# A change to a kernel

A Trainium2 kernel in raw Bass. Each change is traced through the code before it is run; then its result is given, and at the end why.

## The inputs

From the reference program:

~~~python
D_MODEL = 1024
BATCH = 1
SEQ = 256
DEPTH = 1
MLA_HEADS = 8
MLA_NOPE = 64
MLA_ROPE = 32
MLA_QK = MLA_NOPE + MLA_ROPE
MLA_V = 64
MLA_W = MLA_HEADS * MLA_V
MLA_Q_RANK = 256
MLA_KV_RANK = 128
ROPE_THETA = 10000.0
Q_BLOCK = 128
RWKV_HEADS = 8
RWKV_N = 64
RWKV_W = RWKV_HEADS * RWKV_N
DECAY_LORA = 64
AAA_LORA = 64
GATE_LORA = 128
MIX_W = MLA_W + RWKV_W
MLA_IN = MLA_Q_RANK + MLA_KV_RANK + MLA_ROPE
RWKV_IN = 3 * RWKV_W + DECAY_LORA + AAA_LORA + GATE_LORA
IN_W = MLA_IN + RWKV_IN
N_GROUPS = 4
EXPERTS_PER_GROUP = 8
N_EXPERTS = N_GROUPS * EXPERTS_PER_GROUP
TOP_K = 2
D_EXPERT = 256
NORM_EPS = 1e-6
LNX_EPS = 64e-5
DEPTH_2 = 2
D_PLE = 256
D_POOL = 512
D_CONV = D_MODEL - D_POOL
POOL_WINDOWS = (2, 4, 8, 16)
N_POOL_GROUPS = len(POOL_WINDOWS)
POOL_GROUP_DIM = D_POOL // N_POOL_GROUPS
CONV_WIDTH = 31
D_IN_PROJ = D_POOL + 2 * D_CONV
D_FF_DENSE = 2816
N_EXPERTS_2 = 8
D_FF_EXPERT = 3584
N_DENSE = (DEPTH_2 + 1) // 2
N_MOE = DEPTH_2 // 2
LN_EPS = 1e-5
def setup_inputs(seed=0):
    out = dict(first_inputs(seed))
    for name, value in second_inputs(seed + 1).items():
        if name != "x":
            out[name + "_2"] = value
    return out
def setup_inputs(seed=0):
    import zlib
    import numpy as np
    out = dict(_drawn_inputs(seed))
    spreads = {}
    factors = {'g_cq': 39.512,
     'rw_k_k': 44.671,
     'rw_k_a': 3.895,
     'rw_lnx_g': 7.944,
     'rw_lnx_b': 34.814,
     'b_group': 39.959,
     'b_expert': 22.173,
     'pool_scale_2': 5.848,
     'conv_b_2': 6.229,
     'conv_ln_g_2': 21.887,
     'conv_ln_b_2': 24.998,
     'g_kn': 16.512,
     'g_ckv': 3.293,
     'g_qn': 3.153,
     'g_mla_out': 6.902,
     'g_ffn': 4.526}
    for name, (base, spread) in spreads.items():
        noise = np.random.default_rng([zlib.crc32(name.encode()), seed]).standard_normal(out[name].shape)
        drawn = base * np.exp(spread * noise) if base else spread * noise
        out[name] = __import__('jax').numpy.asarray(drawn.astype(out[name].dtype))
    for name, factor in factors.items():
        out[name] = (out[name] * factor).astype(out[name].dtype)
    return out
~~~

## The kernel

This version passes the check below. Parts that the changes do not touch are left out, as marked.

~~~python
from contextlib import ExitStack
import numpy as np
import concourse.bass as bass
from concourse import mybir
F32 = mybir.dt.float32
I32 = mybir.dt.int32
U32 = mybir.dt.uint32
ALU = mybir.AluOpType
ACT = mybir.ActivationFunctionType
AX_X = mybir.AxisListType.X
RMAX = bass.bass_isa.ReduceOp.max
P = 128
D = 1024
S = 256
TT = S // P
KD = D // P
# ... lines 17 to 37 left out
D_POOL, D_CONV, CW = 512, 512, 31
IN2 = D_POOL + 2 * D_CONV
NPC = D_POOL // P
WINDOWS = (2, 4, 8, 16)
# ... lines 42 to 48 left out
ROWS = {}
# ... lines 50 to 52 left out
    ROWS[_name] = _at
    _at += _n
NROWS = _at
# ... lines 56 to 73 left out
    def raise_by(self, instruction, name):
        self.raised += 1
        assert self.value[name] == self.raised, (name, self.raised)
        instruction.then_inc(self.sem, 1)
# ... lines 78 to 113 left out
STEPS = {
# ... lines 115 to 129 left out
    "act_front": [
# ... lines 131 to 137 left out
        "y std 1",
    ],
    "dve_front": [
        "x var", "rs diag", *(f"xT {k}" for k in range(8)), "cols", "c var", "c normed", "cT", "mixed r", "qk var 0",
        "qk read 0", "qk 0", "kk", "qk var 1", "qk read 1", "qk 1", "kk var", "mixed low", "kk rec", "kk normed", "cum", "max 1",
        "max 0", "less own", "pT1", "den rec", "mixed v", "tilde", "mla", "mla mixed", "masked 0 0", "masked 0 1", "masked 1 0",
        "masked 1 1", "low 0 0", "low 0 1",
        "invT 0 0", "inv 0 0", "low 1 0", "invT 0 1", "inv 0 1", "low 1 1", "mla var", "bonus rows", "inv 1 0", "inv 1 1", "invT 1 0", "invT 1 1", "inv 2 0", "inv 2 1", "invT 2 0", "invT 2 1", "bonus",
        "inv 3 0", "inv 3 1", "invT 3 0", "invT 3 1", "inv 4 0", "inv 4 1", "invT 4 0", "invT 4 1", "invT 5 0", "invT 5 1", "u 0", "u0", "state 0", "u 1", "y 0", "state 1", "u 2", "y 1", "state 2",
        "y centred 0", "u 3", "y 2", "y var 0", "y gated 0", "y 3", "y centred 1", "mixT 0", "y var 1", "y gated 1",
# ... lines 148 to 155 left out
    "moe1_act": [
        "squares 0", "std 0", "xT 0", "xT 1", "squares 1", "xT 3", "std 1", "exp",
    ],
    "moe1_dve": [
# ... lines 160 to 166 stand in the diff
        "conv in 1 0", "conv in 1 1", "conv in 1 2", "conv 3 1", "pool 1", "conv sum 1", "conv squares 1", "mix 1",
        "xT ffn 1 0", "xT ffn 1 1", "xT ffn 1 2", "xT ffn 1 3", "logits", "places", "pT 1", "ple 1", "xT ple 1 0",
        "xT ple 1 1", "ple gate 1 0 0", "xT ple 1 2", "xT ple 1 3", "ple gate 1 0 1", "ple gate 1 1 0", "ple gate 1 1 1",
# ... lines 170 to 188 stand in the diff
    "dense_pe": dense_pe_steps(),
    "dense_act": dense_act_steps(),
    "dense_dve": dense_dve_steps(),
}
def build(nc, x, positions, g_mix, w_in, g_cq, w_uq, g_ckv, w_uk, w_uv, g_qn, g_kn, g_mla_out, rw_mu, rw_w0, rw_w2,
# ... lines 194 to 197 left out
    with ExitStack() as ctx:
# ... lines 199 to 205 left out
        x_sb = sb("x_sb", [P, TT, D])
        xn = sb("xn", [P, TT, D])
        xT = sb("xT", [P, KD, S])
        work = sb("work", [P, 14368])
        c_sb = sb("c_sb", [P, TT, C_W])
        ident = sb("ident", [P, P])
        ones = sb("ones", [P, P])
        before = sb("before", [P, P])
        iota = sb("iota", [P, P])
# ... lines 215 to 218 left out
        cols = sb("cols", [P, NROWS])
# ... lines 220 to 225 left out
        ps = ctx.enter_context(nc.psum_tensor("ps", [P, 8, 512], F32))
        def cut(base, at, *shape):
            n = int(np.prod(shape))
            v = base[:, at:at + n]
            names = "abcde"[:len(shape)]
            if len(shape) == 1:
                return v
            return v.rearrange(f"p ({' '.join(names)}) -> p {' '.join(names)}", **dict(zip(names[1:], shape[1:])))
        def spread(v, axis, n):
            v = v.unsqueeze(axis)
            return v.to_broadcast([*v.shape[:axis], n, *v.shape[axis + 1:]])
# ... lines 237 to 311 left out
        mean, var = tiny(16), tiny(16)
# ... lines 313 to 316 left out
        pool_step, act_step, dve_step = sem("pool_step"), sem("act_step"), sem("dve_step")
# ... lines 318 to 357 left out
        w_both = cut(rtr, 0, KD, 8 + E1)
        b_both = cut(rtr, KD * (8 + E1), 8 + E1)
        w_router = cut(rtr, (KD + 1) * (8 + E1), KD, E2)
# ... lines 361 to 366 stand in the diff
        yv = cut(work, 5432, NPC, S)
        sv = cut(work, 6456, NPC, S)
        mT = cut(work, 7480, KD, S)
        TILE, TAPS, WX = P // 4, CW // 4 + 1, S + CW - 3
        tap_w = cut(xn[:, :, :].rearrange("p t n -> p (t n)"), 0, 4, TAPS, 2, TILE)
        by_tap = cut(work, 7480, 2, 4, WX)
        quarter = cut(small, 340, TILE)
        mean_b = cut(work, 9528, S)
        rstd_b = cut(work, 9784, S)
        lnp = cut(work, 10040, 4, D)
        c_flat = c_sb[:, :, :].rearrange("p t n -> p (t n)")
        conv_rows = cut(c_flat, 0, L2, P)
        cw = cut(c_flat, 2 * P, CW, NPC)
        rc = cut(c_flat, 2 * P + CW * NPC, NPC, 16)
# ... lines 381 to 401 left out
        ld_rtr, ld_conv, ld_pool, ld_lnp, ld_p = sem("ld_rtr"), sem("ld_conv"), sem("ld_pool"), sem("ld_lnp"), sem("ld_p")
# ... lines 403 to 406 left out
        q_sel, q_gath, q_xg, q_scT, q_silu, q_hid, q_hT, q_hTs, q_yg, q_scat, q_add, q_turn = (
            sem("q_" + n) for n in ("sel", "gathered", "xg", "scT", "silu", "hidden", "hT", "hTs", "yg", "scattered", "added",
# ... lines 409 to 413 left out
        e_sel, e_gath, e_xg, e_scT, e_turn, e_silu, e_hid, e_hT, e_hTs, e_yg, e_scat, e_add = (
            sem("e_" + n) for n in ("sel", "gathered", "xg", "scT", "turned", "silu", "hidden", "hT", "hTs", "yg", "scattered", "added"))
        run_rows, run_silu, run_hid, run_hTd, run_hTs, run_sel_w, run_sel, run_gath, run_xg, run_scT, run_y, run_scat, run_add = (
            sem("run_" + n) for n in ("rows", "silu", "hidden", "hT", "hTs", "sel_w", "sel", "gathered", "xg", "scT", "y",
# ... lines 418 to 424 left out
        q_y_left, q_yg_left, q_scat_left, q_add_left = (
            sem("q_" + n + "_left") for n in ("y", "yg", "scattered", "added"))
        q_sel_w, q_shift, e_sel_w, e_shift = sem("q_sel_w"), sem("q_shift"), sem("e_sel_w"), sem("e_shift")
# ... lines 428 to 433 stand in the diff
            return (0, 2, 6, 4)[n]
        def gram_bank(t, m):
            return (2, 0, 6, 4)[2 * t + m]
# ... lines 437 to 443 left out
        UD_AT = [sum(UD[:u]) for u in range(len(UD))]
        DOWN = [4] * 5 + [2]
        assert sum(UD) == FD and sum(DOWN) * P == FD
# ... lines 447 to 470 left out
        def by_chunk(v):
            return v.rearrange("p (k q) -> p k q", k=KD)
# ... lines 473 to 641 left out
        def _(sp):
            for t in range(TT):
                sp.dma_start(x_sb[:, t, :], x[0, t * P:(t + 1) * P, :]).then_inc(ld_x, 16)
# ... lines 645 to 750 left out
            def shifts(l):
                for jj in range(2):
                    sp.wait_ge(*bl["dve"](f"conv in {l} {2 + jj}"))
                    for g in range(4):
                        for r in range(4):
                            n = min(WX, CW - 1 + S - r)
                            sp.dma_start(by_tap[TILE * r:TILE * (r + 1), jj, g, 0:n],
                                         vp[TILE * g:TILE * (g + 1), 2 + jj, r:r + n]).then_inc(ld_shift[jj], 16)
# ... lines 759 to 851 left out
            for t in range(TT):
                for n in range(2):
                    half = slice(n * 512, (n + 1) * 512)
                    sp.wait_ge(*bl["dve"](f"x 1 {t} {n}"))
                    sp.dma_start(out[0, t * P:(t + 1) * P, half], x_sb[:, t, half]).then_inc(out_written, 16)
            sp.wait_ge(out_written, 16 * 2 * TT)
        @block.gpsimd
        def _(pool):
            count = [0]
            def link(ins):
                count[0] += 1
                ins.then_inc(pool_step, 1)
                pool.wait_ge(pool_step, count[0])
# ... lines 865 to 868 left out
            pool.wait_ge(*consts("ones"))
# ... lines 870 to 926 left out
            pool.wait_ge(*dve_f("cols"))
# ... lines 928 to 931 left out
            pool.wait_ge(*act_f("c squares"))
            pool.dma_start(conv_rows[0:CW * NPC], conv_w_2.rearrange("l j (c b) -> (j c) l b", b=P)).then_inc(ld_conv, 16)
# ... lines 934 to 948 left out
            pool.wait_ge(*bp("conv in 0 0"))
            for l in range(L2):
                if l == 1:
                    pool.wait_ge(*bd("ln2 0 1"))
# ... lines 953 to 966 left out
        def _(act):
            count = [0]
            def link(ins):
                count[0] += 1
                ins.then_inc(act_step, 1)
                act.wait_ge(act_step, count[0])
            def rowload(name, src, n):
                act.dma_start(rows[ROWS[name]:ROWS[name] + n, :], src).then_inc(ld_rows, 16)
            act.wait_ge(*consts("ident"))
# ... lines 976 to 979 left out
            act.wait_ge(*dve_f("x var"))
# ... lines 981 to 1016 left out
            act.wait_ge(*act_f("c squares"))
            act.wait_ge(*dve_f("c var"))
# ... lines 1019 to 1026 left out
            def qkv_in(t, between=()):
# ... lines 1028 to 1033 left out
                act.wait_ge(*dve_f(f"qk var {t}"))
# ... lines 1035 to 1050 left out
            act.wait_ge(*dve_f("kk var"))
# ... lines 1052 to 1059 left out
            def sigmoids(to, bank, rows_of, name):
                act.wait_ge(*pe_f(f"low rank {name}"))
                for j in range(J):
                    b = ROWS[rows_of] + j
                    ins = act.activation(to[:, j, :], ps[:, bank + j // 2, (j % 2) * S:(j % 2 + 1) * S], ACT.Sigmoid,
                                         bias=cols[:, b:b + 1])
# ... lines 1066 to 1106 left out
            for n in range(1, len(LVL)):
# ... lines 1108 to 1110 left out
                if n == 1:
# ... lines 1112 to 1115 left out
                    act.wait_ge(*dve_f("mla var"))
                    act_f.raise_by(act.activation(sd_mla, ss_mla, ACT.Sqrt), "mla std")
                if n == 2:
                    act.wait_ge(*pe_f("g"))
                    act.wait_ge(*act_f("mla std"))
# ... lines 1121 to 1126 left out
            for t in range(TT):
                act.wait_ge(*dve_f(f"y centred {t}"))
                act_f.raise_by(act.activation(y_q[:, t, :], y_t[:, t, :], ACT.Square), f"y squares {t}")
                act.wait_ge(*dve_f(f"y var {t}"))
# ... lines 1131 to 1133 left out
            for t in range(TT):
# ... lines 1135 to 1139 left out
                act.wait_ge(*m1d(f"var {t}"))
# ... lines 1141 to 1148 left out
            def quad_act(it):
                act.wait_ge(q_turn, it + 1)
                act.activation(sc_T, ps[:, 3, 256:512].rearrange("p (t n) -> p t n", t=TT), ACT.Copy).then_inc(q_scT, 1)
# ... lines 1152 to 1154 left out
                act.activation(yg_q.rearrange("p (b n) -> p b n", b=2), ps[:, 4:6, :], ACT.Copy).then_inc(q_yg, 1)
            def last_quad_act():
                act.wait_ge(q_turn, NQ)
                act.activation(sc_T, ps[:, 3, 256:512].rearrange("p (t n) -> p t n", t=TT), ACT.Copy).then_inc(q_scT, 1)
# ... lines 1159 to 1161 left out
                act.activation(yg_q[:, 0:512], ps[:, 4, :], ACT.Copy).then_inc(q_yg_left, 1)
                act.wait_ge(used1, NQ * HALVES)
                act.activation(yg_q[:, 512:D], ps[:, 5, :], ACT.Copy).then_inc(q_yg, 1)
# ... lines 1165 to 1172 left out
            def turned_half(when, b, bank):
                act.wait_ge(*bp(f"xT {when} {b}"))
                t, g = b // 2, b % 2
                ba.raise_by(act.activation(xT[:, 4 * g:4 * g + 4, t * P:(t + 1) * P],
                                           ps[:, bank, :].rearrange("p (k t) -> p k t", k=4), ACT.Copy), f"xT {when} {b}")
            def turned_x(l, when, second=2):
                for b in range(4):
                    turned_half(when, b, b if b < 2 else second + b % 2)
# ... lines 1181 to 1187 stand in the diff
                    act.wait_ge(*(bp(f"conv in {l} {i}") if i < NPC - 1 else read((MIX0, MIX1)[l] + 1)))
                    ba.raise_by(act.activation(sv[:, i, :], ps[:, i, S:2 * S], ACT.Sigmoid), f"gate {l} {i}")
                act.wait_ge(*read((MIX0, MIX1)[l] + 2))
                act.wait_ge(*bd(f"pads {l}"))
                ba.raise_by(act.activation(up[:, :, 16:].rearrange("p (b a) t -> p b a t", b=2),
# ... lines 1193 to 1200 stand in the diff
                ba.raise_by(act.activation(rstd_b, rstd_b, ACT.Sqrt), f"conv std {l}")
                act.wait_ge(*bd(f"conv normed {l}"))
                for j in range(NPC):
                    g, b = ROWS["ln_g"] + l * NPC + j, ROWS["ln_b"] + l * NPC + j
                    ins = act.activation(sv[:, j, :], yv[:, j, :], ACT.Silu, bias=cols[:, b:b + 1], scale=cols[:, g:g + 1])
                    if j < NPC - 1:
                        link(ins)
                ba.raise_by(ins, f"silu {l}")
                act.wait_ge(*read((MIX0, MIX1)[l] + 3))
                ba.raise_by(act.activation(mT[:, 4:8, :].rearrange("p (b a) t -> p b (a t)", b=2), ps[:, 2:4, :], ACT.Copy),
                            f"conv out {l}")
                for t in range(TT):
                    act.wait_ge(*bd(f"ln1 var {l} {t}"))
                    ba.raise_by(act.activation(rstd[:, t:t + 1], rstd[:, t:t + 1], ACT.Sqrt), f"ln1 std {l} {t}")
                    for g in range(2):
                        turned_half(f"ffn {l}", 2 * t + g, (2, 4)[l == 0] * t + g)
            def last_tail_act():
                for t in range(TT):
                    act.wait_ge(*bd(f"ln2 var 1 {t}"))
                    ba.raise_by(act.activation(rstd[:, t:t + 1], rstd[:, t:t + 1], ACT.Sqrt), f"ln2 std 1 {t}")
# ... lines 1221 to 1224 left out
                for t in range(TT):
                    for n in range(2):
                        act.wait_ge(*bp(f"ple gate 1 {t} {n}"))
                        ba.raise_by(act.activation(gate_s[:, t, n * 512:(n + 1) * 512], ps[:, GATE_AT[t][n], :], ACT.Sigmoid),
                                    f"ple gate 1 {t} {n}")
            def tail_act():
                for t in range(TT):
                    act.wait_ge(*bd(f"ln2 var 0 {t}"))
# ... lines 1233 to 1235 left out
                for t in range(TT):
                    for n in range(2):
                        act.wait_ge(*(read(PLE0 + 2) if (t, n) == (1, 1) else bp(f"ple gate 0 {t} {n}")))
# ... lines 1239 to 1262 left out
            def team_act(g):
                team, last = TEAMS[g], g == len(TEAMS) - 1
                for u in range(NU):
# ... lines 1266 to 1275 left out
                    for n in range(2) if last and u == NU - 1 else ():
                        act.wait_ge(ln_spread, n + 1)
                        for h in range(2):
                            act.activation(lnp[:, 2 + n, h * 512:(h + 1) * 512], ps[:, 6 + h, :], ACT.Copy).then_inc(ln_copied, 1)
                    for r in team if u == NU - 1 else ():
                        act.wait_ge(*eaten(r, "w2", u))
                        s = side_of(r)
                        if last:
                            act.activation(x_y[s][:, 0:512], ps[:, 4 + 2 * s, :], ACT.Copy).then_inc(run_y, 1)
                        else:
                            act.activation(x_y[s].rearrange("p (b n) -> p b n", b=2), ps[:, 4 + 2 * s:6 + 2 * s, :],
                                           ACT.Copy).then_inc(run_y, 1)
            def expert_act(e):
                it = e + E2
                for u in range(UNITS):
# ... lines 1291 to 1295 left out
                    if u == 2:
                        act.wait_ge(e_turn, e + 1)
                        act.activation(sc_T, ps[:, 6, 0:2 * P].rearrange("p (t n) -> p t n", t=TT), ACT.Copy).then_inc(e_scT, 1)
                act.wait_ge(used, it * len(MOE) + read_moe("w2", UNITS - 1))
                act.activation(yg.rearrange("p (b n) -> p b n", b=2), ps[:, 4:6, :], ACT.Copy).then_inc(e_yg, 1)
# ... lines 1301 to 1308 left out
        def _(pe):
            mm, turn_ = pe.matmul, pe.transpose
            pe.wait_ge(*consts("ident"))
# ... lines 1312 to 1317 left out
            pe.wait_ge(*consts("ones"))
# ... lines 1319 to 1343 left out
            def feature(i, u):
                f0 = C_W + (2 * i + u) * P
                bank = 1 if (i, u) == (5, 0) else feat_bank(i)
# ... lines 1347 to 1373 left out
            pe.wait_ge(*dve_f("c normed"))
# ... lines 1375 to 1398 left out
            pe.wait_ge(*act_f("kk squares"))
# ... lines 1400 to 1407 left out
            pe.wait_ge(*dve_f("kk rec"))
# ... lines 1409 to 1425 left out
            pe.wait_ge(*dve_f("kk normed"))
# ... lines 1427 to 1443 left out
            pe.wait_ge(*dve_f("den rec"))
# ... lines 1445 to 1497 left out
            pe.wait_ge(*act_f("mla squares"))
# ... lines 1499 to 1647 left out
            def turn_tile(src, stage, name, t, waits, bank=None):
# ... lines 1649 to 1689 left out
            def experts_of_quad(it, last=False):
                pe.wait_ge(q_sel, it + 1)
                for t in range(TT):
                    ins = turn_(ps[:, 3, 256 + t * P:256 + (t + 1) * P], sc_sel[:, t, :], ident[:, :])
                ins.then_inc(q_turn, 1)
                pe.wait_ge(q_xg, it * 2 + 1)
                for n in range(2):
                    for j in range(4):
                        pe.wait_ge(*half_landed(4 * n + j, it))
                    for k in range(KD):
                        if (n, k) == (0, 4):
                            pe.wait_ge(q_xg, it * 2 + 2)
                        for j in range(4):
                            ins = mm(ps[32 * j:32 * j + 32, 2, n * F1:(n + 1) * F1], xg[:, k, 32 * j:32 * j + 32],
                                     half_place(4 * n + j, it)[:, k * F1:(k + 1) * F1], start=(k == 0), stop=(k == KD - 1),
                                     tile_position=(0, 32 * j))
                    ins.then_inc(used1, 4)
                pe.wait_ge(q_hid, it + 1)
                for c in range(2):
                    ins = turn_(ps[:, 3, c * P:(c + 1) * P], hh_q.rearrange("p (q c) -> p c q", c=2)[:, c, :], ident[:, :])
                ins.then_inc(q_hT, 1)
# ... lines 1711 to 1716 stand in the diff
                    pe.wait_ge(*half_landed(8 + j, it))
                for c in range(2):
                    for n in range(2):
                        for j in range(4):
                            ins = mm(ps[32 * j:32 * j + 32, 4 + n, :], hT_q[:, c, 32 * j:32 * j + 32],
                                     half_place(8 + j, it)[:, c * D + n * 512:c * D + (n + 1) * 512],
                                     start=(c == 0), stop=(c == 1), tile_position=(0, 32 * j))
                ins.then_inc(used1, 4)
            def last_down():
                for n in range(2):
                    for c in range(2):
# ... lines 1728 to 1731 left out
                        for j in range(4):
                            ins = mm(ps[32 * j:32 * j + 32, 4 + n, :], hT_q[:, c, 32 * j:32 * j + 32],
                                     half_place(i, NQ - 1)[:, j * 512:(j + 1) * 512],
                                     start=(c == 0), stop=(c == 1), tile_position=(0, 32 * j))
# ... lines 1736 to 1741 stand in the diff
                    pe.wait_ge(q_scT, NQ)
                else:
                    pe.wait_ge(q_yg, NQ)
                for t in range(TT):
# ... lines 1746 to 1768 left out
            with nc.body("more_quads", valid_engines=[pe.engine]):
                with pe.Fori(1, extra + 1) as r:
                    with pe.Fori(0, NQ) as q:
                        gather_quad(r * NQ + q)
# ... lines 1773 to 1778 stand in the diff
            def has(n):
                pe.wait_ge(landed[(n + 1) % PLACES], 16 * (n // PLACES + 1))
            def mixer_pe(l, n0):
                if l == 0:
                    for g in range(2):
# ... lines 1784 to 1815 stand in the diff
                    else:
                        ins.then_inc(used, 2)
                has(n0 + 2)
                w_pool = chunked(place(n0 + 2), 512)
# ... lines 1820 to 1824 left out
                pe.wait_ge(*ba(f"gate {l} {NPC - 1}"))
                for jj in range(2):
                    pe.wait_ge(ld_shift[jj], 16 * 16 * (l + 1))
                    for i in range(TAPS):
                        for g in range(4):
                            ins = mm(ps[TILE * g:TILE * (g + 1), 0, jj * S:(jj + 1) * S], tap_w[:, g, i, jj, :],
                                     by_tap[:, jj, g, 4 * i:4 * i + S], start=(i == 0), stop=(i == TAPS - 1),
                                     tile_position=(0, TILE * g))
                bp.raise_by(ins, f"conv 3 {l}")
                has(n0 + 3)
                pe.wait_ge(ld_pool, 16 * (l + 1))
                pe.wait_ge(*bd(f"pooled {l}"))
                for g in range(NPC):
# ... lines 1838 to 1864 stand in the diff
                    for k in range(NPC):
# ... lines 1866 to 1872 stand in the diff
                    for n in range(2):
                        ins = mix_out(t, 1, n)
                    if t == 0:
                        bp.raise_by(ins, f"mix {l}")
                    else:
                        ins.then_inc(used, 2)
            def last_ple_pe():
# ... lines 1880 to 1882 left out
                def gate(t, n):
# ... lines 1884 to 1886 left out
                    bp.raise_by(ins, f"ple gate 1 {t} {n}")
                turn_tile(x_sb, bp, "xT ple 1", 0, [bd("ln2 1 0")], 4)
                pe.wait_ge(ld_gate_w, 16 * KD)
                pe.wait_ge(*ba("xT ple 1 1"))
                gate(0, 0)
                turn_tile(x_sb, bp, "xT ple 1", 1, [bd("ln2 1 1")], 4)
                gate(0, 1)
# ... lines 1894 to 1896 left out
            def ple_pe(n0):
# ... lines 1898 to 1912 left out
                def gate(t, n):
# ... lines 1914 to 2073 left out
                        kw = {} if width == P else {"tile_position": (0, at)}
# ... lines 2075 to 2109 left out
            def down_piece(r, u, a):
                g = team_of(r)
                bank, turned = 4 + 2 * side_of(r), mid_buffers(r, u)[1]
# ... lines 2113 to 2128 left out
                        kw = {} if width == P else {"tile_position": (0, at)}
# ... lines 2130 to 2294 left out
        def _(dve):
            count = [0]
            tt, ts, stt, red, rec, cp = (dve.tensor_tensor, dve.tensor_scalar, dve.scalar_tensor_tensor, dve.tensor_reduce,
                                         dve.reciprocal, dve.tensor_copy)
            def link(ins):
                count[0] += 1
                ins.then_inc(dve_step, 1)
                dve.wait_ge(dve_step, count[0])
            def mark(stage, ins, name):
                stage.raise_by(ins, name)
                dve.wait_ge(*stage(name))
            dve.wait_ge(*act_f("x squares 1"))
            mark(dve_f, ts(ss_x, ss_x, 1.0 / D, EPS, ALU.mult, ALU.add), "x var")
            dve.wait_ge(*act_f("x std"))
            link(rec(rs_x, rs_x))
            dve.wait_ge(*consts("ident"))
# ... lines 2311 to 2318 left out
            dve.wait_ge(*pe_f("cols"))
# ... lines 2320 to 2335 left out
            dve.wait_ge(*act_f("c squares"))
            link(ts(ss_c[:, :, 0:1], ss_c[:, :, 0:1], 1.0 / Q_RANK, EPS, ALU.mult, ALU.add))
            mark(dve_f, ts(ss_c[:, :, 1:2], ss_c[:, :, 1:2], 1.0 / KV_RANK, EPS, ALU.mult, ALU.add), "c var")
            dve.wait_ge(*act_f("c std"))
# ... lines 2340 to 2353 left out
            def mix(f0, f1):
# ... lines 2355 to 2363 left out
            def rope(t):
                dve.wait_ge(*act_f(f"qk squares {t}"))
# ... lines 2366 to 2369 left out
                dve.wait_ge(*act_f(f"qk std {t}"))
# ... lines 2371 to 2404 left out
            dve.wait_ge(*act_f("kk std"))
# ... lines 2406 to 2427 left out
            dve.wait_ge(*act_f("kk squares"))
# ... lines 2429 to 2526 left out
            def variance(t):
                _, _, var_h = heads_of(t)
                dve.wait_ge(*act_f(f"y squares {t}"))
                link(red(var_h, y_q[:, t, :].rearrange("p (h n) -> p h n", n=N), AX_X, ALU.add))
                mark(dve_f, ts(var_h, var_h, 1.0 / N, LNX_EPS, ALU.mult, ALU.add), f"y var {t}")
            def gated(t):
                y_h, _, var_h = heads_of(t)
                dve.wait_ge(*act_f(f"y std {t}"))
# ... lines 2535 to 2577 left out
            def scale_of(t):
                dve.wait_ge(*m1a(f"squares {t}"))
                mark(m1d, ts(ss_x[:, t:t + 1], ss_x[:, t:t + 1], 1.0 / D, EPS, ALU.mult, ALU.add), f"var {t}")
                dve.wait_ge(*m1a(f"std {t}"))
# ... lines 2582 to 2684 left out
            def add_last_quad():
                dve.wait_ge(q_add, 2 * NQ - 1)
                for t in range(TT):
                    dve.wait_ge(q_scat_left, t + 1)
                    dve.tensor_tensor(x_sb[:, t, 0:512], x_sb[:, t, 0:512], ps[:, 6 - 2 * t, :], ALU.add).then_inc(q_add_left, 1)
                dve.wait_ge(q_add_left, TT)
                for t in range(TT):
                    dve.wait_ge(q_scat, 2 * NQ - 1 + t)
                    dve.tensor_tensor(x_sb[:, t, 512:D], x_sb[:, t, 512:D], ps[:, 7 - 2 * t, :], ALU.add).then_inc(q_add, 1)
# ... lines 2694 to 2696 left out
            with dve.If(extra > 0):
                with dve.Fori(1, extra + 1) as r:
                    dve.tensor_scalar(slot[:, :, :], slot[:, :, :], -float(CAP1), None, ALU.add).then_inc(q_shift, 1)
                    with dve.Fori(0, NQ) as q:
                        select_quad(q, r * NQ + q, r)
                        take_quad(r * NQ + q)
                        hidden_quad(r * NQ + q)
# ... lines 2704 to 2712 stand in the diff
                x_t = x_sb[:, t, :]
                for b in range(2):
                    link(dve.bn_stats(stats[:, t, b, :], x_sb[:, t, b * 512:(b + 1) * 512]))
                link(dve.bn_aggr(mv[:, t, :], stats[:, t].rearrange("p b n -> p (b n)")))
                mark(bd, ts(rstd[:, t:t + 1], mv[:, t, 1:2], LN_EPS, None, ALU.add), f"{which} var {l} {t}")
                if t == 0:
                    if (l, which) == (1, "ln2"):
# ... lines 2720 to 2723 left out
                dve.wait_ge(*ba(f"{which} std {l} {t}"))
                link(rec(rstd[:, t:t + 1], rstd[:, t:t + 1]))
# ... lines 2726 to 2736 left out
                mark(dd, tt(b12, b22, b12, ALU.subtract), f"T3 {m}")
            def mixer_dve(l):
                if l > 0:
# ... lines 2740 to 2749 stand in the diff
                for n, (j, tap) in enumerate((j, tap) for j in range(2) for tap in range(CW)):
                    if n % 13 == 0 and n // 13 < NPC:
                        conv_in(n // 13)
                    b = ROWS["conv_b"] + l * NPC + j
                    if tap == 0:
                        link(ts(yv[:, j, :], vp[:, j, 0:S], cw[:, 0, j:j + 1], cols[:, b:b + 1], ALU.mult, ALU.add))
                    else:
                        ins = stt(yv[:, j, :], vp[:, j, tap:tap + S], cw[:, tap, j:j + 1], yv[:, j, :], ALU.mult, ALU.add)
                        if (j, tap) < (1, CW - 1):
                            link(ins)
                        else:
                            mark(bd, ins, f"conv {l}")
# ... lines 2762 to 2764 left out
                link(tt(sum_b[:, 1:, 3:W], sum_a[:, 1:, 3:W], sum_a[:, 1:, 1:W - 2], ALU.add))
                link(tt(sum_a[:, 2:, 7:W], sum_b[:, 2:, 7:W], sum_b[:, 2:, 3:W - 4], ALU.add))
                link(tt(sum_b[:, 3:, 15:W], sum_a[:, 3:, 15:W], sum_a[:, 3:, 7:W - 8], ALU.add))
                for g, (w, src) in enumerate(zip(WINDOWS, (sum_a, sum_b, sum_a, sum_b))):
# ... lines 2769 to 2782 stand in the diff
                link(rec(rstd_b, rstd_b))
                mark(bd, tt(yv, yv, spread(rstd_b, 1, NPC), ALU.mult), f"conv normed {l}")
                if l == 0:
                    first_sums(0)
                    third_sums(0)
                for t in range(TT):
                    dve.wait_ge(*(bp(f"mix {l}") if t == 0 else read((MIX0, MIX1)[l] + 5)))
                    b = 4 + 2 * t
                    x_t = x_sb[:, t, :].rearrange("p (b n) -> p b n", b=2)
                    link(stt(x_t, x_t, ALPHA, ps[:, b:b + 2, :], ALU.mult, ALU.add))
                    layer_norm(l, "ln1", 0, 1, t)
            def tail_dve(l):
                dve.wait_ge(*read(PLE0))
                for t in range(TT):
                    for n in range(2):
                        dve.wait_ge(*ba(f"ple gate {l} {t} {n}"))
                        half = slice(n * 512, (n + 1) * 512)
                        link(tt(gate_s[:, t, half], gate_s[:, t, half], ps[:, 2 * t + n, :], ALU.mult))
                        mark(bd, tt(x_sb[:, t, half], x_sb[:, t, half], gate_s[:, t, half], ALU.add), f"x {l} {t} {n}")
# ... lines 2802 to 2808 left out
            def combine(m, q, left, i, op, name):
# ... lines 2810 to 2815 left out
                else:
                    link(tt(sum_1[:, 0:f], left[:, 0:f], product(i)[:, 0:f], op))
                    dve.wait_ge(*da(f"silu {g} {q}"))
# ... lines 2819 to 2956 left out
            def run_take(r, bank):
                if r == 0:
                    dve.wait_ge(first_gath, 1)
                    dve.tensor_copy(run_x(r)[:, 0:4, :], ps[:, bank, :].rearrange("p (k s) -> p k s", k=4)).then_inc(first_xg, 1)
                dve.wait_ge(run_gath, r + 1)
                at = 4 if r == 0 else 0
                dve.tensor_copy(run_x(r)[:, at:KD, :].rearrange("p (b k) s -> p b k s", k=4),
                                ps[:, bank + at // 4:bank + 2, :].rearrange("p b (k s) -> p b k s", k=4)).then_inc(run_xg, 1)
# ... lines 2965 to 3069 left out
            with dve.If(extra2 > 0):
# ... lines 3071 to 3073 left out
                dve.tensor_scalar(slot_of[:, :, E2:EXTRA], slot_of[:, :, TWICE:TWICE + 1], -float(CAP2), None, ALU.add).then_inc(e_shift, 1)
# ... lines 3075 to 3089 left out
            for t in range(TT):
                for n in range(2):
                    half = slice(n * 512, (n + 1) * 512)
                    dve.wait_ge(*ba(f"ple gate 1 {t} {n}"))
# ... lines 3094 to 3115 left out
~~~

## The check

Each version is built for the chip and then run in the instruction-level simulator with its race detector on. The run must end, and the outputs must be finite and agree with the reference within bounds. A version can fail by a data race, a semaphore race, a deadlock, NaN or inf, wrong values, a read of memory that it has not written, or a refusal by the build. The simulator fills memory that was never written with NaN and refuses most reads of bytes that still belong to an earlier tile.

## Change 1, to the kernel above

~~~diff
--- before.py
+++ after.py
@@ -160,7 +160,7 @@
         "var 0", "xn 0", "xT 2", "var 1", "mask", "xn 1", "diffs", "over", "done",
     ],
     "block2_pe": [
-        "xT mix 0 0", "xT mix 0 2", "xT mix 0 1", "xT mix 0 3", "taps 0", "conv in 0 0", "conv in 0 1", "conv in 0 2",
+        "xT mix 0 0", "xT mix 0 2", "xT mix 0 1", "xT mix 0 3", "conv in 0 0", "conv in 0 1", "conv in 0 2",
         "conv 3 0", "pool 0", "conv sum 0", "conv squares 0", "mix 0", "xT ffn 0 0", "xT ffn 0 1", "xT ffn 0 2",
         "xT ffn 0 3", "pT 0", "xT ple 0 0", "xT ple 0 1",
         "ple gate 0 0 0", "xT ple 0 2", "xT ple 0 3", "ple gate 0 0 1", "ple gate 0 1 0", "xT mix 1 0", "xT mix 1 1", "xT mix 1 2", "xT mix 1 3", "taps 1",
@@ -170,19 +170,19 @@
     ],
     "block2_act": [
         "xT mix 0 0", "xT mix 0 2", "xT mix 0 1", "xT mix 0 3", "gate 0 0", "gate 0 1", "gate 0 2",
-        "gate 0 3", "pool in 0", "conv 3 0", "squares 0", "conv std 0", "silu 0", "conv out 0", "ln1 std 0 0",
+        "gate 0 3", "pool in 0", "conv 2 0", "conv 3 0", *(f"pool out 0 {g}" for g in range(4)), "squares 0", "conv std 0", "silu 0", "conv out 0", "ln1 std 0 0",
         "xT ffn 0 0", "xT ffn 0 1", "ln1 std 0 1", "xT ffn 0 2", "xT ffn 0 3", "pT 0", "ln2 std 0 0", "xT ple 0 0", "xT ple 0 1", "ln2 std 0 1", "xT ple 0 2", "xT ple 0 3", "ple gate 0 0 0",
         "ple gate 0 0 1", "ple gate 0 1 0", "ple gate 0 1 1", "xT mix 1 0", "xT mix 1 1", "xT mix 1 2", "xT mix 1 3", "gate 1 0", "gate 1 1", "gate 1 2",
-        "gate 1 3", "pool in 1", "conv 3 1", "squares 1", "conv std 1", "silu 1", "conv out 1",
+        "gate 1 3", "pool in 1", "conv 2 1", "conv 3 1", *(f"pool out 1 {g}" for g in range(4)), "squares 1", "conv std 1", "silu 1", "conv out 1",
         "ln1 std 1 0", "xT ffn 1 0", "xT ffn 1 1", "ln1 std 1 1", "xT ffn 1 2", "xT ffn 1 3", "x kept 0", "x kept 1",
         "exp", "pT 1", "ln2 std 1 0", "xT ple 1 0", "xT ple 1 1", "ln2 std 1 1", "xT ple 1 2", "xT ple 1 3",
         "ple gate 1 0 0", "ple gate 1 0 1", "ple gate 1 1 0", "ple gate 1 1 1",
     ],
     "block2_dve": [
         "pads 0", "taps 0", "conv in 0 0", "conv in 0 1", "conv in 0 2", "conv in 0 3", "conv 0", "pooled 0",
-        "pool out 0", "centred 0", "conv var 0", "conv normed 0", "ln1 var 0 0", "ln1 0 0", "ln1 var 0 1", "ln1 0 1", "ln2 var 0 0", "ln2 0 0", "ln2 var 0 1",
+        "total 0", "centred 0", "total of squares 0", "conv var 0", "conv normed 0", "ln1 var 0 0", "ln1 0 0", "ln1 var 0 1", "ln1 0 1", "ln2 var 0 0", "ln2 0 0", "ln2 var 0 1",
         "ln2 0 1", "x 0 0 0", "x 0 0 1", "x 0 1 0", "x 0 1 1", "pads 1", "taps 1", "conv in 1 0", "conv in 1 1", "conv in 1 2", "conv in 1 3",
-        "conv 1", "pooled 1", "pool out 1", "centred 1", "conv var 1", "conv normed 1", "ln1 var 1 0", "ln1 1 0", "ln1 var 1 1",
+        "conv 1", "pooled 1", "total 1", "centred 1", "total of squares 1", "conv var 1", "conv normed 1", "ln1 var 1 0", "ln1 1 0", "ln1 var 1 1",
         "ln1 1 1", "mask", "over", "diffs", "ln2 var 1 0", "ln2 1 0", "ln2 var 1 1", "ln2 1 1", "x 1 0 0",
         "x 1 0 1", "x 1 1 0", "x 1 1 1",
     ],
@@ -361,6 +361,7 @@
         rtr_ready = sem("rtr_ready")
         up = cut(work, 0, NPC, 16 + S)
         sum_a = cut(work, 1088, NPC, 16 + S)
+        half_sums = cut(work, 1088, 2, S)
         sum_b = cut(work, 2176, NPC, 16 + S)
         pooled = cut(work, 3264, NPC, S)
         vp = cut(work, 4288, NPC, CW - 1 + S)
@@ -428,6 +429,7 @@
         ld_gate_w, ld_ple_w = sem("ld_gate_w"), sem("ld_ple_w")
         ld_shift = [sem(f"ld_shift_{jj}") for jj in range(2)]
         EARLY = 2
+        FIRST_TURN = (0, 2, 4, 3)
         def feat_bank(i):
             return (4, 6, 2, 4, 5, 2, 7)[i]
         def turned_bank(n):
@@ -1181,7 +1183,7 @@
             def mixer_act(l):
                 if l == 0:
                     for b in (0, 2, 1, 3):
-                        turned_half("mix 0", b, b)
+                        turned_half("mix 0", b, FIRST_TURN[b])
                 else:
                     turned_x(l, f"mix {l}")
                 for i in range(NPC):
@@ -1193,8 +1195,13 @@
                                            ps[:, 4:6, :].rearrange("p b (a t) -> p b a t", a=2), ACT.Copy), f"pool in {l}")
                 act.wait_ge(*bp(f"conv 3 {l}"))
                 b = ROWS["conv_b"] + l * NPC + 2
-                link(act.activation(yv[:, 2, :], ps[:, 0, 0:S], ACT.Identity, bias=cols[:, b:b + 1]))
+                ba.raise_by(act.activation(yv[:, 2, :], ps[:, 0, 0:S], ACT.Identity, bias=cols[:, b:b + 1]), f"conv 2 {l}")
                 ba.raise_by(act.activation(yv[:, 3, :], ps[:, 0, S:2 * S], ACT.Identity, bias=cols[:, b + 1:b + 2]), f"conv 3 {l}")
+                act.wait_ge(*bp(f"pool {l}"))
+                for g in range(NPC):
+                    i = ROWS["pool_scale"] + l * NPC + g
+                    ins = act.activation(mT[:, g, :], ps[:, 6 + g // 2, (g % 2) * S:(g % 2 + 1) * S], ACT.Copy, scale=cols[:, i:i + 1])
+                    ba.raise_by(ins, f"pool out {l} {g}")
                 act.wait_ge(*bd(f"centred {l}"))
                 ba.raise_by(act.activation(sv, yv, ACT.Square), f"squares {l}")
                 act.wait_ge(*bd(f"conv var {l}"))
@@ -1711,6 +1718,8 @@
                 pe.wait_ge(q_hTs, it + 1)
                 pe.wait_ge(q_add, 2 * it + 1)
                 if last:
+                    pe.wait_ge(ld_conv, 16)
+                    turn_taps(0, 1)
                     last_down()
                     return
                 for j in range(4):
@@ -1736,6 +1745,15 @@
                     if n == 0:
                         ins.then_inc(q_y_left, 1)
                 ins.then_inc(used1, 4)
+            def turn_taps(l, bank):
+                ins = turn_(ps[:, bank, 0:CW * NPC], conv_rows[0:CW * NPC, l, :], ident[0:CW * NPC, 0:CW * NPC])
+                for r in range(4):
+                    for g in range(4):
+                        ins = mm(ps[TILE * r:TILE * (r + 1), bank, P + 16 * g:P + 16 * (g + 1)],
+                                 conv_rows[0:CW * NPC, l, TILE * g:TILE * (g + 1)],
+                                 ident[0:CW * NPC, :].rearrange("q (i m) -> q i m", m=16)[:, :, 4 * r + 2:4 * r + 4],
+                                 start=True, stop=True, tile_position=(0, TILE * r))
+                return ins
             def scatter_side(n):
                 if n == 0:
                     pe.wait_ge(q_yg_left, 1)
@@ -1773,6 +1791,7 @@
                         experts_of_quad(r * NQ + q)
                         scatter_quad(r * NQ + q)
                 pe.wait_ge(more_added1, 1)
+                turn_taps(0, 1)
                 pe.drain().then_inc(more_done1, 1)
                 pe.br("quads_done")
             nc.switch_bb("quads_done")
@@ -1784,32 +1803,30 @@
                         for t in range(TT):
                             pe.wait_ge(*((q_add, 2 * NQ + t) if g else (q_add_left, 1 + t)))
                             for k in range(4):
-                                ins = turn_(ps[:, 2 * t + g, k * P:(k + 1) * P], by_chunk(x_sb[:, t, :])[:, 4 * g + k, :], ident[:, :])
+                                ins = turn_(ps[:, FIRST_TURN[2 * t + g], k * P:(k + 1) * P], by_chunk(x_sb[:, t, :])[:, 4 * g + k, :], ident[:, :])
                             bp.raise_by(ins, f"xT mix 0 {2 * t + g}")
-                    pe.wait_ge(ld_conv, 16)
                 else:
                     turn_x(x_sb, bp, f"xT mix {l}", lambda t: [bd(f"x 0 {t} {n}") for n in range(2)])
-                ins = turn_(ps[:, 6, 0:CW * NPC], conv_rows[0:CW * NPC, l, :], ident[0:CW * NPC, 0:CW * NPC])
-                for r in range(4):
-                    for g in range(4):
-                        ins = mm(ps[TILE * r:TILE * (r + 1), 6, P + 16 * g:P + 16 * (g + 1)],
-                                 conv_rows[0:CW * NPC, l, TILE * g:TILE * (g + 1)],
-                                 ident[0:CW * NPC, :].rearrange("q (i m) -> q i m", m=16)[:, :, 4 * r + 2:4 * r + 4],
-                                 start=True, stop=True, tile_position=(0, TILE * r))
-                bp.raise_by(ins, f"taps {l}")
+                if l == 1:
+                    bp.raise_by(turn_taps(1, 6), "taps 1")
                 halves = [place(n0 + a).rearrange("p (k n) -> p k n", k=4) for a in range(2)]
-                def conv_columns(i, half):
+                def conv_columns(i, half, ks=range(KD)):
                     at = half * D_CONV + i * P
-                    for k in range(KD):
+                    for k in ks:
                         if (i, half, k) == (0, 0, 4):
                             has(n0 + 1)
                         ins = mm(ps[:, i, half * S:(half + 1) * S], halves[k // 4][:, k % 4, at:at + P], xT[:, k, :], start=(k == 0),
                                  stop=(k == KD - 1))
                     return ins
                 has(n0)
+                if l == 0:
+                    pe.wait_ge(*ba("xT mix 0 2"))
+                    conv_columns(0, 0, range(4))
+                    pe.wait_ge(*bd("taps 0"))
+                    conv_columns(1, 0, range(4))
                 pe.wait_ge(*ba(f"xT mix {l} 3"))
                 for i in range(NPC):
-                    conv_columns(i, 0)
+                    conv_columns(i, 0, range(4 if l == 0 and i < 2 else 0, KD))
                     ins = conv_columns(i, 1)
                     if i < NPC - 1:
                         bp.raise_by(ins, f"conv in {l} {i}")
@@ -1838,27 +1855,25 @@
                     w = place(n0 + 3)[:, 4 * 512 + g * P:4 * 512 + (g + 1) * P]
                     ins = mm(ps[:, 6 + g // 2, (g % 2) * S:(g % 2 + 1) * S], w, pooled[:, g, :], start=True, stop=True)
                 bp.raise_by(ins, f"pool {l}")
-                pe.wait_ge(*bd(f"conv {l}"))
-                pe.wait_ge(*ba(f"conv 3 {l}"))
-                for j in range(NPC):
-                    ins = mm(ps[:, 1, 0:S], ones[:, :], yv[:, j, :], start=(j == 0), stop=(j == NPC - 1))
-                bp.raise_by(ins, f"conv sum {l}")
+                pe.wait_ge(*bd(f"total {l}"))
+                bp.raise_by(mm(ps[:, 1, 0:S], ones[:, :], mean_b, start=True, stop=True), f"conv sum {l}")
                 has(n0 + 4)
                 pe.wait_ge(*ba(f"pool in {l}"))
-                pe.wait_ge(*bd(f"pool out {l}"))
                 wo = [place(n0 + 4 + a).rearrange("p (k n) -> p k n", k=4) for a in range(2)]
-                def mix_out(t, a, n):
-                    for k in range(4):
+                def mix_out(t, a, n, ks=range(4)):
+                    for k in ks:
+                        if (t, a, n) == (0, 0, 0):
+                            pe.wait_ge(*ba(f"pool out {l} {k}"))
                         ins = mm(ps[:, 4 + 2 * t + n, :], mT[:, 4 * a + k, t * P:(t + 1) * P],
                                  wo[a][:, k, n * 512:(n + 1) * 512], start=(a == 0 and k == 0), stop=(a == 1 and k == 3))
                     return ins
                 mix_out(0, 0, 0)
-                pe.wait_ge(*ba(f"squares {l}"))
-                for j in range(NPC):
-                    ins = mm(ps[:, 1, S:2 * S], ones[:, :], sv[:, j, :], start=(j == 0), stop=(j == NPC - 1))
-                bp.raise_by(ins, f"conv squares {l}")
-                mix_out(0, 0, 1)
+                mix_out(0, 0, 1, range(1))
+                pe.wait_ge(*bd(f"total of squares {l}"))
+                bp.raise_by(mm(ps[:, 1, S:2 * S], ones[:, :], rstd_b, start=True, stop=True), f"conv squares {l}")
+                mix_out(0, 0, 1, range(1, 4))
                 mix_out(1, 0, 0)
+                mix_out(1, 0, 1, range(2))
                 pe.wait_ge(*ba(f"silu {l}"))
                 pw = place(n0 + 3)[:, 0:4 * 512].rearrange("p (k n) -> p k n", k=4)
                 for j in range(NPC):
@@ -1866,7 +1881,7 @@
                         ins = mm(ps[:, 2 + j // 2, (j % 2) * S:(j % 2 + 1) * S], pw[:, k, j * P:(j + 1) * P], sv[:, k, :],
                                  start=(k == 0), stop=(k == NPC - 1))
                 ins.then_inc(used, 1)
-                mix_out(1, 0, 1)
+                mix_out(1, 0, 1, range(2, 4))
                 pe.wait_ge(*ba(f"conv out {l}"))
                 has(n0 + 5)
                 for t in range(TT):
@@ -2704,9 +2719,6 @@
                         add_quad(r * NQ + q)
                 dve.drain().then_inc(more_added1, 1)
             dve.wait_ge(q_add, 2 * NQ + 1)
-            for g, w in enumerate(WINDOWS):
-                link(ts(rc[:, g, :], iota[:, 0:16], 1.0, float(w), ALU.add, ALU.min))
-            link(rec(rc, rc))
             link(red(quarter, ident[:, :].rearrange("p (b c) -> p c b", c=TILE), AX_X, ALU.add))
             mark(m1d, dve.memset(up[:, :, 0:16], 0.0), "done")
             def layer_norm(l, which, gain, bias, t):
@@ -2740,10 +2752,15 @@
                     link(dve.memset(up[:, :, 0:16], 0.0))
                 link(dve.memset(by_tap[:, :, :, WX - 1:WX], 0.0))
                 mark(bd, dve.memset(vp[:, :, 0:CW - 1], 0.0), f"pads {l}")
-                dve.wait_ge(*bp(f"taps {l}"))
-                link(cp(cw.rearrange("p j c -> p (j c)"), ps[:, 6, 0:CW * NPC]))
-                mark(bd, tt(tap_w.rearrange("p g i j c -> p (g i j) c"), spread(ps[:, 6, P:P + 64], 2, TILE), spread(quarter, 1, 64),
+                taps_at = (1, 6)[l]
+                dve.wait_ge(*bp(("xT mix 0 3", "taps 1")[l]))
+                link(cp(cw.rearrange("p j c -> p (j c)"), ps[:, taps_at, 0:CW * NPC]))
+                mark(bd, tt(tap_w.rearrange("p g i j c -> p (g i j) c"), spread(ps[:, taps_at, P:P + 64], 2, TILE), spread(quarter, 1, 64),
                             ALU.mult), f"taps {l}")
+                if l == 0:
+                    for g, w in enumerate(WINDOWS):
+                        link(ts(rc[:, g, :], iota[:, 0:16], 1.0, float(w), ALU.add, ALU.min))
+                    link(rec(rc, rc))
                 def conv_in(j):
                     dve.wait_ge(*ba(f"gate {l} {j}"))
                     mark(bd, tt(vp[:, j, CW - 1:], sv[:, j, :], ps[:, j, 0:S], ALU.mult), f"conv in {l} {j}")
@@ -2769,14 +2786,17 @@
                     link(stt(pooled[:, g, 16:], src[:, g, 32:], 1.0 / w, up[:, g, 32:], ALU.mult, ALU.subtract))
                     link(tt(pooled[:, g, 0:16], src[:, g, 16:32], rc[:, g, :], ALU.mult))
                 mark(bd, tt(pooled[:, :, 0:16], pooled[:, :, 0:16], up[:, :, 16:32], ALU.subtract), f"pooled {l}")
-                dve.wait_ge(*bp(f"pool {l}"))
-                g = ROWS["pool_scale"] + l * NPC
-                mark(bd, tt(mT[:, 0:4, :].rearrange("p (b a) t -> p b a t", b=2), ps[:, 6:8, :].rearrange("p b (a t) -> p b a t", a=2),
-                            spread(cols[:, g:g + 4].rearrange("p (b a) -> p b a", b=2), 3, S), ALU.mult), f"pool out {l}")
+                link(tt(mean_b, yv[:, 0, :], yv[:, 1, :], ALU.add))
+                dve.wait_ge(*ba(f"conv 2 {l}"))
+                link(tt(mean_b, mean_b, yv[:, 2, :], ALU.add))
                 dve.wait_ge(*ba(f"conv 3 {l}"))
+                mark(bd, tt(mean_b, mean_b, yv[:, 3, :], ALU.add), f"total {l}")
                 dve.wait_ge(*bp(f"conv sum {l}"))
                 link(ts(mean_b, ps[:, 1, 0:S], 1.0 / D_CONV, None, ALU.mult))
                 mark(bd, tt(yv, yv, spread(mean_b, 1, NPC), ALU.subtract), f"centred {l}")
+                dve.wait_ge(*ba(f"squares {l}"))
+                link(tt(half_sums, sv[:, 0:2, :], sv[:, 2:4, :], ALU.add))
+                mark(bd, tt(rstd_b, half_sums[:, 0, :], half_sums[:, 1, :], ALU.add), f"total of squares {l}")
                 dve.wait_ge(*bp(f"conv squares {l}"))
                 mark(bd, ts(rstd_b, ps[:, 1, S:2 * S], 1.0 / D_CONV, LN_EPS, ALU.mult, ALU.add), f"conv var {l}")
                 dve.wait_ge(*ba(f"conv std {l}"))
~~~

### Trace

1. The diff, in order.
 - STEPS: bp loses "taps 0". ba gains "conv 2 l" and four "pool out l g". bd loses "pool out l" and gains "total l" and "total of squares l".
 - `half_sums` = work 1088..1600, over `sum_a`.
 - `FIRST_TURN = (0, 2, 4, 3)` picks the PSUM banks of the first block-2 transposes, on PE and on ACT.
 - ACT: "conv 2" is raised in place of a link, and the pool-out scaling (banks 6, 7 to mT 0..3) moves here from DVE.
 - PE: `turn_taps(0, 1)` runs in the last quad and again after the extra quads. `ld_conv` is waited there.
 - PE mixer: early half columns into banks 0 and 1. The sums over features now take `mean_b` and `rstd_b`. The `mix_out` calls are split.
 - DVE: `rc` is computed later, the taps are read from bank 1 or 6, the bp("pool") wait and its multiply are removed, and partial sums go into `mean_b` and `rstd_b`.

2. Do the raised names agree with the lists? `raise_by` asserts each position. ACT raises pool in, conv 2, conv 3, pool out 0..3, squares: the list's order. DVE raises pooled, total, centred, total of squares, conv var, conv normed: equal. PE raises xT mix 0 0, 2, 1, 3, then conv in 0 0, with no taps 0; for l=1, "taps 1" follows xT mix 1 3. No mismatch.

3. Is bank 4 free for transpose b=2? With g=0, t=1 PE waits `q_add_left` ≥ 2. `add_last_quad` reads `ps[:, 6 - 2 * t, :]`, bank 6 for t=0 and bank 4 for t=1, and each add increments `q_add_left`. At 2 the bank-4 read is complete. Bank 5 is read by the later `q_add` add, but it is another bank. ACT reads the same `FIRST_TURN[b]` that PE writes. Closed by `(q_add_left, 1 + t)`.

4. Do the taps in bank 1 survive until DVE copies them? In the last quad the printed matmuls use banks 2, 3, 4 and 5, and the additions read 4 to 7. The gather's banks are in left-out lines; on the extra path `turn_taps(0, 1)` is run again after `more_added1`. The transposes avoid bank 1. DVE waits for bp "xT mix 0 3", issued after the taps; the Trainium skill's TensorE page states that matmuls complete in program order. PE's first write to bank 1 is `conv_columns(1, 0, range(4))`, behind `bd("taps 0")`. That order is held at both ends.

5. Are the split accumulations sound? Bank 0, columns 0..255: k=0 starts, k=1..3 add, and then bank 1 opens for i=1. The loop resumes i=0 at k=4 with start false, `has(n0 + 1)` being met at (0, 0, 4), and only then does (0, 1) start in bank 0. Bank 1 resumes at i=1, k=4, with no start in bank 1 between. By the Trainium skill's PSUM page a start clears its own bank's bits only, so neither partial sum is lost. Operands: xT k=0..3 come from halves b=0 and b=2; ACT's order is 0, 2, 1, 3 and PE waits for "xT mix 0 2". For i=2, 3 all eight k run after "xT mix 0 3". These hold.

6. Pool out on ACT: it waits bp "pool l", which PE raises after conv 3, so overwriting by_tap through mT[0..3] (7480..8504) is ordered. PE's `mix_out(0, 0, 0)` waits for pool out k at k=0..3, before any write to banks 6 and 7 in `mix_out(1, 0, 0)`. A PSUM read with an SBUF column scale is legal for ACT. Bank 4 is opened by (0,0,0) and bank 5 by (0,0,1), separate banks; the extra split of n=1 starts only at k=0.

7. `half_sums` over `sum_a`: the last printed readers of `sum_a` are the pooled steps on the same DVE, each linked, before "squares" is waited. `rstd_b` at 9784..10040 is written after squares; its reader PE waits "total of squares", and DVE overwrites it after bp "conv squares". `rc` is written by linked DVE ops before its use in pooled. The moved `ld_conv` wait still precedes the first read of `conv_rows`.

8. `mean_b` has a new and earlier writer: `link(tt(mean_b, yv[:, 0, :], yv[:, 1, :], ALU.add))`, right after mark "pooled l". What lies at those addresses? `mean_b = cut(work, 9528, S)` covers 9528..9784. `by_tap = cut(work, 7480, 2, 4, WX)`: WX = 256 + 31 - 3 = 284, so its size is 2 × 4 × 284 = 2272 and it covers 7480..9752. The two overlap on 9528..9752. That is jj=1, g=3: its row starts at 7480 + 4·284 + 3·284 = 9468, so elements 60..283 of it lie in `mean_b`.

9. Who uses those elements? SP's `shifts` writes them by DMA, raising `ld_shift[1]`. PE reads `by_tap[:, jj, g, 4 * i:4 * i + S]` with TAPS = 31 // 4 + 1 = 8: i=0 reads 0..255, i=3 reads 12..267, i=7 reads 28..283. With jj=1, g=3 every trip reads into the overlap. PE announces the end of this by bp "conv 3 l".

10. Is DVE behind that announcement at the first add? Its printed waits before it are ba gates 0..3 for `conv_in`, its own links and "pooled". Gate 3 is what PE itself waits for before conv 3, so it lies before the reads, not after them. "pool in" on ACT waits for `read(MIX + 2)` and the pads; ACT raises it before it waits for bp "conv 3", so even a wait on it in the left-out lines before the pooling sums would not cover conv 3. "pooled" flows from DVE to PE, the wrong direction. DVE has no printed wait on `ld_shift` either.

11. Which wait held this before? The old DVE code ran `dve.wait_ge(*bp(f"pool {l}"))` after pooled, and PE raises pool after conv 3; `mean_b` was first written after that and after "conv sum". The change moves that wait to ACT. The replacement `dve.wait_ge(*ba(f"conv 2 {l}"))` does follow conv 3, but stands after the first add. The second and third adds are ordered; the first is not.

12. Could the left-out lines between "conv" and the first sum wait for conv 3? They are unchanged, and the printed later waits on "conv 2" and "conv 3" are the ones placed for that. Nothing printed orders the add with PE's reads or with the shift DMA's writes. The long tap chain on DVE makes the likely timing harmless for values, yet it is no order.

13. Forecast: names, accumulation, banks and pool out come out consistent. The first write of `mean_b` over the tail of `by_tap` is unordered with PE's conv 3 reads already in layer 0, whatever the schedule. A detector that looks for missing order should report a data race; wrong values are only a remote consequence of bad timing.

Verdict before the run: it fails with a data race (chance of passing: 8 in 100).

### Result

The version failed with a data race.

~~~text
RaceCondition: Single-core race (core 0)
WRITE(work) without proper synchronization with prior op READ(work) which is PE instruction #2118, but this WRITE is only synchronized with PE instructions through #2082.
Prior Instruction I-5213 :  PE Matmult out=[dt.float32@ps_set+393472:[[4096, 32], [1, 256]]] in=[dt.float32@work_set+9468:[[14368, 128], [1, 256]], dt.float32@xn_set+1568:[[2048, 128], [1, 32]]] start_tensor_calc=True stop_tensor_calc=False tile_size=(128, 32) tile_position=(0, 96) 
Current Instruction I-10265 : DVE TensorTensor wait:S[block2_dve]>=8 out=[dt.float32@work_set+9528:[[14368, 128], [1, 256]]] in=[dt.float32@work_set+5432:[[14368, 128], [1, 256]], dt.float32@work_set+5688:[[14368, 128], [1, 256]]] op=AluOpType.add  update:S[dve_step]++1
~~~

## Trying a fix

Steps 8 to 11 found this: DVE I-10265 writes `mean_b` at 9528 behind only block2_dve>=8, while PE #2118 reads `by_tap` from 9468; DVE is synchronized through #2082. The first add needs conv 3 behind it. The existing "conv 2" wait supplies that once moved above it.

~~~diff
--- before.py
+++ after.py
@@ -2787,6 +2787,6 @@
                     link(tt(pooled[:, g, 0:16], src[:, g, 16:32], rc[:, g, :], ALU.mult))
                 mark(bd, tt(pooled[:, :, 0:16], pooled[:, :, 0:16], up[:, :, 16:32], ALU.subtract), f"pooled {l}")
+                dve.wait_ge(*ba(f"conv 2 {l}"))
                 link(tt(mean_b, yv[:, 0, :], yv[:, 1, :], ALU.add))
-                dve.wait_ge(*ba(f"conv 2 {l}"))
                 link(tt(mean_b, mean_b, yv[:, 2, :], ALU.add))
                 dve.wait_ge(*ba(f"conv 3 {l}"))
~~~

ACT raises "conv 2" only after bp "conv 3", which follows every `by_tap` read and both shift waits, so all writes to `mean_b` become ordered. No cycle arises: conv 3 needs nothing from DVE after "conv in 3". Counts and names stay as they are. `rstd_b` starts at 9784, past `by_tap`'s end at 9752. The remaining risk is a second fault in left-out lines, such as the gather's use of bank 1. Chance of passing: 88 in 100.

The patched version passed the check.

The pass confirms that this order cures the data race, and that no second fault shows behind it; the patched version was not run on a chip. What is given up is the possible overlap of the first add with the end of conv 3 and with ACT's "conv 2" activation. The rest of the change stays. Another place to mend, untested: put the first add's result in `rstd_b`, clear of `by_tap` and idle then as far as the printed lines show, and let the second add read it there and write `mean_b`.

## Why change 1 failed

A write must be ordered after every earlier read and write of the same bytes, through whatever view they are made. In the old code the first write of `mean_b` stood after DVE's waits on bp "pool", ba "conv 3" and bp "conv sum", each of which follows conv 3; the new first add stands after none of them.

On a chip the order is also missing: the Trainium skill's architecture page calls unsynchronised concurrent access a real hazard. Sums could enter the fourth convolution block, in its last 32 channels (jj=1, g=3), if DVE ran ahead; how often was not measured.

The trace in hindsight. Steps 8 to 11 decided it. Two details of the trace are loose: step 10 leaves out DVE's wait on "xT mix 0 3" or "taps 1", which PE also raises before conv 3, and in step 6 bank 7 is first written by `mix_out(1, 0, 1, range(2))`, not by `mix_out(1, 0, 0)`. Step 12 left open the lines between "conv" and the first sum; the message settles that doubt, since it counts DVE as synchronised with PE only up to a point before the reported read. Step 4 left the gather's banks unseen. The patched version keeps the taps in bank 1, the early columns, pool out on ACT and `half_sums`, so the doubts of steps 3 to 7 are settled for the simulator on the paths that the check's inputs take, not for a chip.

To carry over. When a change makes a scratch buffer's first write earlier or drops a wait before it, compute the address ranges of every view cut from the same storage and find the order that puts the write after the last earlier read and the last earlier write of the shared bytes.
